# A change to a kernel

A Trainium2 kernel in raw Bass for eight cores. Each change is traced through the code before it is run; then its result is given, and at the end why.

## The inputs

From the reference program:

~~~python
D_MODEL = 1024
BATCH = 8
SEQ = 2048
DEPTH = 2
DEC_BATCH = 128
DEC_SEQ = 8
PAST_LEN = 16384
D_MIX = D_MODEL
D_A = D_MIX // 2
A_HEADS = 8
A_HEAD_DIM = D_A // A_HEADS
CHUNK = 128
D_B = D_MIX // 4
CONV_B = 31
D_C = D_MIX - D_A - D_B
CONV_C = 3
D_IN = 2 * D_A + 2 * D_B + 3 * D_C
D_FF = 4 * D_MODEL
EPS = 1e-6
def setup_inputs(seed: int = 0) -> dict:
    key = jax.random.key(seed)
    ks = jax.random.split(key, 24)
    nrm = lambda k, shp, sc: jax.random.normal(k, shp, jnp.float32) * sc
    return {
        "x_prompt": nrm(ks[0], (BATCH, SEQ, D_MODEL), 1.0),
        "x_sample": nrm(ks[1], (DEC_BATCH, DEC_SEQ, D_MODEL), 1.0),
        "state_conv_b": nrm(ks[2], (DEPTH, DEC_BATCH, CONV_B - 1, D_B), 0.5),
        "state_conv_c": nrm(ks[3], (DEPTH, DEC_BATCH, CONV_C - 1, D_C), 0.5),
        "norm1_g": 1.0 + nrm(ks[4], (DEPTH, D_MODEL), 0.02),
        "w_in": nrm(ks[5], (DEPTH, D_MODEL, D_IN), D_MODEL ** -0.5),
        "a_ln_g": 1.0 + nrm(ks[6], (DEPTH, D_A), 0.02),
        "a_ln_b": nrm(ks[7], (DEPTH, D_A), 0.02),
        "a_ws": nrm(ks[8], (DEPTH, A_HEADS, CHUNK, CHUNK), CHUNK ** -0.5),
        "a_bias": 1.0 + nrm(ks[9], (DEPTH, A_HEADS, CHUNK), 0.02),
        "b_conv_w": nrm(ks[10], (DEPTH, CONV_B, D_B), CONV_B ** -0.5),
        "b_conv_b": nrm(ks[11], (DEPTH, D_B), 0.02),
        "b_ln_g": 1.0 + nrm(ks[12], (DEPTH, D_B), 0.02),
        "b_ln_b": nrm(ks[13], (DEPTH, D_B), 0.02),
        "c_conv_w": nrm(ks[14], (DEPTH, CONV_C, D_C), CONV_C ** -0.5),
        "w_out": nrm(ks[15], (DEPTH, D_MIX, D_MODEL), D_MIX ** -0.5),
        "norm2_g": 1.0 + nrm(ks[16], (DEPTH, D_MODEL), 0.02),
        "w_ff1": nrm(ks[17], (DEPTH, D_MODEL, D_FF), D_MODEL ** -0.5),
        "w_ff2": nrm(ks[18], (DEPTH, D_FF, D_MODEL), D_FF ** -0.5),
        "norm_f_g": 1.0 + nrm(ks[19], (D_MODEL,), 0.02),
    }
~~~

## The kernel

This version passes the check below. Parts that the changes do not touch are left out, as marked.

~~~python
import numpy as np
from contextlib import ExitStack
import concourse.bass as bass
import concourse.mybir as mybir
from concourse.bass_utils import run_bass_kernel_spmd
F32 = mybir.dt.float32
BF16 = mybir.dt.bfloat16
AF = mybir.ActivationFunctionType
ALU = mybir.AluOpType
D = 1024
DA = 512
DB = 256
# ... lines 13 to 44 left out
def halos(m):
    return m + 1 - m // 9
# ... lines 47 to 51 left out
def NC(q):
    return sum(NSEQ[:q])
# ... lines 54 to 58 left out
def b1(k):
    return sum(NBLK * n1u(i) for i in range(k))
def b2(k):
    return sum(2 * NBLK * NTF[i] for i in range(k))
# ... lines 63 to 75 left out
    return max(x for x in range(n1u(k)) if unit1(k, b, x)[1] == j) + 1
def slotuse(t, k):
    return sum(1 for i in range(k + 1) if t < NTF[i])
def piece_of(l, t):
    for k in range(NK):
        if FLY[k] == l and FT0[k] <= t < FT0[k] + NTF[k]:
            return k, t - FT0[k]
def group_of(l, t):
    return 9 * l + t // 2
def last_group(k):
    return group_of(FLY[k], FT0[k] + NTF[k] - 1)
def ending(m):
    for k in range(NK):
        if last_group(k) == m:
            return k
    return None
def early_tiles(k, j):
    t0, n = groups1(k)[j]
    cut = tile0(last_group(k)) - FT0[k]
    return t0, min(t0 + n, cut) - t0
def h2_loads(k, j):
    return sum(1 for i in range(k + 1) if len(groups1(i)) > j and early_tiles(i, j)[1] > 0)
def straight(m):
    return ending(m) is not None
def f1_late(m):
# ... lines 101 to 106 stand in the diff
    u = []
    for b in range(NBLK):
        u += [(k, b, 1, i) for i in range(n1u(k))]
        u += [(k, b, 2, i) for i in range(2 * NTF[k])]
    return u
def place_units():
    at = {}
    np_ = len(POS)
    for k in range(NK - 1):
        (m0, p0), (m1, p1) = WINDOW[k]
        first, last = m0 * np_ + POS.index(p0), m1 * np_ + POS.index(p1)
        ws = [WEIGHT[s % np_] * (1 if s // np_ % 9 == 8 else 2) for s in range(first, last + 1)]
        units = stage_units(k)
        tot, cum, done = sum(ws), 0, 0
        for s, w in zip(range(first, last + 1), ws):
            cum += w
            upto = (cum * len(units) + tot - 1) // tot
            at.setdefault(s, []).extend(units[done:upto])
            done = upto
        assert done == len(units)
    return at
PLACE = place_units()
def units_at(m, pos):
    return PLACE.get(m * len(POS) + POS.index(pos), [])
class Sems:
    pass
def build_nc():
# ... lines 134 to 164 left out
    xf = nc.dram_tensor("xf", [T, D], F32).ap()
# ... lines 166 to 169 left out
    with ExitStack() as es:
        def sb(name, shape, dt):
            return es.enter_context(nc.sbuf_tensor(name, list(shape), dt))
        def sem(name):
            return es.enter_context(nc.semaphore(name))
# ... lines 175 to 178 left out
        h2T = sb("h2T", [128, 6, 8, 128], BF16)
# ... lines 180 to 184 left out
        uv = sb("uv", [128, 2, D], BF16)
        cat = sb("cat", [128, 8, 256], BF16)
        gv = sb("gv", [128, 2, DA], F32)
        G = sb("G", [128, 2, 286], F32)
        CX = sb("CX", [128, 2, 258], F32)
        acc = sb("acc", [128, 2, 256], F32)
        tcp = sb("tcp", [128, 512], F32)
        th = sb("th", [128, 512], F32)
        wsT = sb("wsT", [128, 8, 128], BF16)
        BD = sb("BD", [128, 8, 128], BF16)
        BB = sb("BB", [128, 4, 128], F32)
        ident = sb("ident", [128, 128], F32)
        cA = sb("cA", [128, 128], F32)
        cB = sb("cB", [128, 36], F32)
        GS = sb("GS", [128, 2, NQ, 38], F32)
        CXS = sb("CXS", [128, 2, NQ, 10], F32)
        gfb = sb("gfb", [128, D], F32)
        rlt = sb("rlt", [128, 3 * 384], BF16)
        ident_bf = sb("ident_bf", [128, 128], BF16)
        hst = sb("hst", [128, 256], F32)
        ones_bf = sb("ones_bf", [128, 64], BF16)
        mhalf = sb("mhalf", [128, 2], F32)
        tab = sb("tab", [128, 1], F32)
        nst = sb("nst", [128, 2, 3, 2], F32)
        vst = sb("vst", [128, 2, 10], F32)
# ... lines 210 to 215 stand in the diff
        xnf = xn[:].rearrange("p t d -> p (t d)").bitcast(F32)
        psb = [p[:].bitcast(BF16) for p in ps]
        uT = uv[:, 0, :].rearrange("p (c t) -> p c t", c=4)
        vn = uv[:, 1, :].rearrange("p (t c) -> p t c", t=2)
        h2s = uv[:].rearrange("p t (c n) -> p t c n", c=8)
        yt = tcp[:].rearrange("p (t c) -> p t c", t=2)
        so = cat[:].rearrange("p a b -> p (a b)").bitcast(F32).rearrange("p (s c) -> p s c", s=4)
        Wm = [XF[:, i, :].rearrange("p (h s) -> p h s", h=8) for i in range(2)]
        wsT1 = XF[:, 2, 0:512].bitcast(BF16).rearrange("p (h s) -> p h s", h=8)
        BD1 = XF[:, 2, 512:1024].bitcast(BF16).rearrange("p (h s) -> p h s", h=8)
        BB1 = XF[:, 3, 0:512].rearrange("p (b t) -> p b t", b=4)
        Sel = XF[0:8, 3, 512:640]
        Msk = XF[:, 3, 640:768]
        tmx = [XF[0:8, 4, 0:512], XF[0:8, 4, 512:1024]]
        cstA = XF[:, 5, 0:128]
        cstB = XF[:, 5, 128:256]
        WSL = [wsT, wsT1]
        BDL = [BD, BD1]
        BBL = [BB, BB1]
        def bcw(l, k, c):
            j = l * 62 + k * 2 + c
            return cA[:, j:j + 1]
        def bcb(l, c):
            j = 124 + l * 2 + c
            return cA[:, j:j + 1]
        def blg(l, c):
            return cB[:, l * 2 + c:l * 2 + c + 1]
        def blb(l, c):
            return cB[:, 4 + l * 2 + c:5 + l * 2 + c]
        def ccw(l, k, c):
            j = 8 + l * 6 + k * 2 + c
            return cB[:, j:j + 1]
        def lng(l, b):
            return cB[:, 20 + l * 4 + b:21 + l * 4 + b]
        def lnb(l, b):
            return cB[:, 28 + l * 4 + b:29 + l * 4 + b]
        NCST = 36
        def bank_sp(m, i):
# ... lines 254 to 259 stand in the diff
            return i if m == 0 else 4 + i
        def q3(ap):
            return ap.rearrange("p (q t) -> p q t", q=NQ)
        S = Sems()
        S.cst = sem("cst")
        S.wm = [sem("wm0"), sem("wm1")]
        S.bias = [sem("bias0"), sem("bias1")]
        S.win = [sem("win%d" % i) for i in range(7)]
        S.wout = sem("wout")
        S.w = [sem("w%d" % i) for i in range(4)]
        S.xml = [sem("xml0"), sem("xml1")]
        S.lnl = sem("lnl")
        S.hst = sem("hst")
        S.gfl = sem("gfl")
        S.h2l = [sem("h2l0"), sem("h2l1")]
        S.gb = [sem("gb0"), sem("gb1")]
        S.xfl = [sem("xfl%d" % i) for i in range(6)]
        S.setl = sem("setl")
        S.xms = [sem("xms0"), sem("xms1")]
        S.hds = sem("hds")
        S.xfs = [sem("xfs%d" % i) for i in range(6)]
        S.spill = sem("spill")
        S.sto = sem("sto")
        S.stp = sem("stp")
        S.ovs = sem("ovs")
        S.consts = sem("consts")
        S.selm = sem("selm")
        S.tril = sem("tril")
        S.p_cst = sem("p_cst")
        S.d_cst = sem("d_cst")
        S.p_ws = sem("p_ws")
        S.a_ws = sem("a_ws")
        S.p_sel = sem("p_sel")
        S.a_sel = sem("a_sel")
        S.p_bd = sem("p_bd")
        S.d_bd = sem("d_bd")
        S.p_rs = sem("p_rs")
        S.d_bb = sem("d_bb")
        S.p_hl = sem("p_hl")
        S.a_hl = sem("a_hl")
        S.a_sq = sem("a_sq")
        S.o_ne = sem("o_ne")
        S.o_rs = sem("o_rs")
        S.d_xn = sem("d_xn")
        S.p_nt = sem("p_nt")
        S.a_nv = sem("a_nv")
        S.p_c = sem("p_c")
        S.p_g = sem("p_g")
        S.p_x = sem("p_x")
        S.p_a = sem("p_a")
        S.p_v = sem("p_v")
        S.p_u = sem("p_u")
        S.p_b = sem("p_b")
        S.p_sp = sem("p_sp")
        S.a_tcp = sem("a_tcp")
        S.a_th = sem("a_th")
        S.a_gv = sem("a_gv")
        S.a_u = sem("a_u")
        S.d_cxh = sem("d_cxh")
        S.d_cx = sem("d_cx")
        S.d_gh = sem("d_gh")
        S.d_g = sem("d_g")
        S.d_cc = sem("d_cc")
        S.d_yc = sem("d_yc")
        S.d_vs = sem("d_vs")
        S.o_vr = sem("o_vr")
        S.d_vn = sem("d_vn")
        S.d_vo = sem("d_vo")
# ... lines 328 to 333 stand in the diff
        S.d_yt = sem("d_yt")
        S.p_yb = sem("p_yb")
        S.a_yb = sem("a_yb")
        S.p_wo = sem("p_wo")
        S.d_wo = sem("d_wo")
        S.a_sc = sem("a_sc")
        S.p_st = sem("p_st")
        S.a_st = sem("a_st")
        S.p_sp8 = sem("p_sp8")
        S.a_sp8 = sem("a_sp8")
        S.p_f1 = sem("p_f1")
        S.a_rl = sem("a_rl")
        S.a_f = sem("a_f")
        S.p_f2 = sem("p_f2")
        S.d_x = sem("d_x")
        S.a_zs = sem("a_zs")
        S.o_ze = sem("o_ze")
        S.o_zr = sem("o_zr")
        S.d_y = sem("d_y")
        NHL = 5
        NSS = 5
        def hl_of(m):
            i = m % 9 - m // 9
            return i if 0 <= i < NHL else None
        def hl_count(m):
            return sum(1 for i in range(m) if hl_of(i) is not None)
# ... lines 360 to 362 left out
        def sync_engine(sp):
            def load_x(m):
# ... lines 365 to 371 left out
                if ly(m) == 0:
                    src = xin
                else:
                    src = xf
# ... lines 376 to 378 left out
                sp.dma_start(out=XM[s][:, 0:n, :], in_=src[t0 * 128:(t0 + n) * 128, :].rearrange("(t p) d -> p t d", p=128)
# ... lines 380 to 394 left out
            def store_x(m):
                s, t0, n = m % 2, tile0(m), nt(m)
                sp.wait_ge(S.d_wo, 2 * TI(m + 1))
# ... lines 398 to 404 left out
            def load_h2(k, j):
# ... lines 406 to 410 left out
                sp.dma_start(out=h2T[:, t0:t0 + n, :, :].rearrange("p t c n -> p t (c n)"),
                             in_=hd[FLY[k]][FT0[k] + t0:FT0[k] + t0 + n].rearrange("t p f -> p t f")).then_inc(S.h2l[j], 16)
            def load_gb(l, i):
                src = [norm1_g, norm2_g][i]
                sp.dma_start(out=gb[i][:], in_=src[l:l + 1, :].partition_broadcast(128)).then_inc(S.gb[i], 16)
# ... lines 416 to 536 left out
        def tensor_engine(pe):
# ... lines 538 to 562 left out
            def a3(m):
# ... lines 564 to 567 left out
                if m > 1:
                    pe.wait_ge(S.d_wo, 2 * TI(m))
# ... lines 570 to 586 left out
            def au(m, j):
# ... lines 588 to 591 left out
                else:
                    pe.wait_ge(S.d_g, 1)
# ... lines 594 to 636 left out
            def n2(m):
                pe.wait_ge(S.d_wo, 2 * TI(m + 1))
                pe.wait_ge(S.d_yt, TI(m + 1))
                if m + 1 < NM:
                    pe.wait_ge(S.d_g, m + 2)
                if m == 0:
                    pe.wait_ge(S.a_nv, NC(qn1(1) + 1))
                if isamp(m):
                    pe.wait_ge(S.a_st, NSS * (ly(m) + 1))
                norm_t(qn2(m), NB2)
            def hist(m):
                i = hl_of(m)
                if i is None:
                    return
                n = hl_count(m)
                pe.wait_ge(S.hst, 16 * (n + 1))
                pe.wait_ge(S.a_nv, NC(qn1(m + 1) + 1))
                r = 120 if i < 4 else 32
                for c in range(2):
                    ins = pe.transpose(ps[4][:, c * 128:c * 128 + r], hst[0:r, c * 128:(c + 1) * 128], ident[0:r, 0:r])
                ins.then_inc(S.p_hl, 1)
            def prompt_states(m):
                l = ly(m)
                if m + 1 < NM:
                    pe.wait_ge(S.a_nv, NC(qn1(m + 1) + 1))
                pe.wait_ge(S.d_yc, m + 1)
                for c in range(2):
                    ins = pe.transpose(ps[4][0:30, c * 128:(c + 1) * 128], G[:, c, 256:286], ident[:])
                ins.then_inc(S.p_sp8, 1)
                pe.wait_ge(S.a_sp8, 2 * l + 1)
# ... lines 667 to 674 stand in the diff
                    pe.wait_ge(S.a_nv, NC(qn1(m + 1) + 1))
                else:
                    pe.wait_ge(S.a_u, 2 * NM)
                for tt in range(nt(m)):
                    for c in range(2):
                        ins = pe.transpose(ps[bank_c1(m)][:, tt * 256 + c * 128:tt * 256 + (c + 1) * 128], acc[:, c, tt * 128:(tt + 1) * 128], ident[:])
                    ins.then_inc(S.p_ct, 1)
            def c2(m):
# ... lines 683 to 689 stand in the diff
                    pe.wait_ge(S.a_sp8, 2 * (ly(m) + 1))
                for c in range(2):
                    for tt in range(nt(m)):
                        ins = pe.transpose(ps[bank_c2(m)][:, c * n + tt * 128:c * n + (tt + 1) * 128], yt[:, tt, c * 128:(c + 1) * 128], ident[:])
                    ins.then_inc(S.p_yb, 1)
            def wo(m):
                pe.wait_ge(S.wout, 64 * (ly(m) + 1))
                pe.wait_ge(S.d_yc, m + 1)
                pe.wait_ge(S.d_ya, 2 * (m + 1))
                pe.wait_ge(S.a_yb, 2 * (m + 1))
                for tt in range(nt(m)):
                    for half in range(2):
                        if tt == 0 and half == 1 and 0 < m < NM - 1:
                            pe.wait_ge(S.a_th, m + 2)
                        if tt == 1 and half == 0 and 0 < m < NM - 1:
                            pe.wait_ge(S.d_g, m + 2)
                        for k in range(8):
                            ins = pe.matmul(ps[bank_wo(m, 2 * tt + half)][:], lhsT=cat[:, k, tt * 128:(tt + 1) * 128],
                                            rhs=Wout[:, k, half * 512:(half + 1) * 512], start=(k == 0), stop=(k == 7))
                        ins.then_inc(S.p_wo, 1)
            def states(m):
                n = NSS * ly(m)
                pe.wait_ge(S.a_sc, 4 * (ly(m) + 1))
                pe.wait_ge(S.d_yt, TI(m + 1))
                if m + 1 < NM:
                    pe.wait_ge(S.d_g, m + 2)
                for s4 in range(4):
                    if s4 >= 2:
                        pe.wait_ge(S.a_st, n + s4 - 1)
                    for c in range(2):
                        ins = pe.transpose(ps[6 + s4 % 2][0:120, c * 128:(c + 1) * 128], [tcp, th][c][:, s4 * 120:(s4 + 1) * 120], ident[:])
                    ins.then_inc(S.p_st, 1)
                pe.wait_ge(S.a_st, n + 3)
                for c in range(2):
                    ins = pe.transpose(ps[6][0:32, c * 128:(c + 1) * 128], [tcp, th][c][:, 480:512], ident[:])
                ins.then_inc(S.p_st, 1)
            def setup(l):
                if l > 0:
                    pe.wait_ge(S.d_bd, 2 * l)
                    pe.wait_ge(S.d_bb, 4 * l)
                    pe.wait_ge(S.a_sel, 2 * l)
                pe.wait_ge(S.tril, l + 1)
                for hg in range(2):
                    for j in range(4):
                        ins = pe.transpose(ps[2 + hg][:, j * 128:(j + 1) * 128], Wm[l][:, hg * 4 + j, :], ident[:])
                    ins.then_inc(S.p_ws, 1)
                pe.wait_ge(S.selm, 1)
                pe.wait_ge(S.d_cst, 3)
# ... lines 738 to 743 left out
                for hg in range(2):
                    pe.wait_ge(S.a_ws, 2 * l + hg + 1)
                    pe.wait_ge(S.a_sel, 2 * l + hg + 1)
# ... lines 747 to 755 left out
            def f1(k, b, i):
                u = b1(k) + b * n1u(k) + i
                uh, j, hc = unit1(k, b, i)
                t0, n_t = groups1(k)[j]
                if first_use(k, b, i):
                    pe.wait_ge(S.w[uh], 32 * (k * NBLK + b + 1))
                if b == 0 and uh == 0 and hc == 0:
                    if h2_loads(k, j) > 0:
                        pe.wait_ge(S.h2l[j], 16 * h2_loads(k, j))
                    if j == len(groups1(k)) - 1:
                        pe.wait_ge(S.a_nv, NC(qn2(last_group(k)) + 1))
                if u >= 2:
                    pe.wait_ge(S.a_rl, u - 1)
                else:
                    pe.wait_ge(S.d_wo, 4)
                n = 128 * n_t
                for c in range(8):
                    ins = pe.matmul(ps[u % 2][:, 0:n], lhsT=W[uh][:, c, hc % 4 * 128:(hc % 4 + 1) * 128], rhs=h2T[:, t0:t0 + n_t, c, :],
                                    start=(c == 0), stop=(c == 7))
                ins.then_inc(S.p_f1, 1)
            def f2(k, b, i):
                u = b2(k) + b * 2 * NTF[k] + i
                half, t = i // NTF[k], i % NTF[k]
                if t == 0:
                    pe.wait_ge(S.w[2 + half], 32 * (k * NBLK + b + 1))
                pe.wait_ge(S.a_f, b1(k) + b * n1u(k) + squares_for(k, b, t))
                if u >= 2:
# ... lines 783 to 788 stand in the diff
                ins.then_inc(S.p_f2, 1)
            def units(us):
                for (k, b, kind, i) in us:
                    if kind == 1:
                        f1(k, b, i)
                    else:
                        f2(k, b, i)
            NB1, NB2 = [7, 4], [6, 7]
            pe.wait_ge(S.consts, 4)
            pe.wait_ge(S.cst, 16 * 7)
            pe.transpose(ps[0][:, 0:128], cstA, ident[:]).then_inc(S.p_cst, 1)
            pe.transpose(ps[1][:, 0:NCST], cstB[0:NCST, :], ident[0:NCST, 0:NCST]).then_inc(S.p_cst, 1)
            n1(0)
            a1(0)
            a2(0)
            for m in range(NM):
                if m == 0:
                    setup(0)
                a3(m)
                units(units_at(m, "A3"))
# ... lines 809 to 814 stand in the diff
                units(units_at(m, "N2"))
                av(m, 0)
                units(units_at(m, "A5"))
                if nt(m) == 2:
                    av(m, 1)
                units(units_at(m, "A6"))
                au(m, 0)
                units(units_at(m, "A7"))
                au(m, 1)
                units(units_at(m, "A8"))
# ... lines 825 to 830 stand in the diff
                units(units_at(m, "N1"))
                if m + 1 < NM:
                    a1(m + 1)
                units(units_at(m, "A1"))
                if m + 1 < NM:
                    a2(m + 1)
                units(units_at(m, "A2"))
                hist(m)
                if isamp(m):
                    prompt_states(m)
                units(units_at(m, "K"))
                c1(m)
                units(units_at(m, "C1"))
                c2(m)
                units(units_at(m, "C2"))
                wo(m)
                if isamp(m):
                    states(m)
                units(units_at(m, "D"))
            units(units_at(NM, "A3"))
            units(units_at(NM, "A4"))
            n2(NM - 1)
            units(units_at(NM, "N2"))
            units(stage_units(NK - 1))
        def scalar_engine(act):
            def norm_sq(m, q):
                if q > 0:
                    act.wait_ge(S.p_nt, NC(q))
                for tt in range(nt(m)):
                    if q == qn2(m):
                        act.wait_ge(S.d_wo, 2 * TI(m) + 2 * tt + 2)
                    ins = act.activation(out=xn[:, tt, :], in_=XM[m % 2][:, tt, :], func=AF.Square, scale=1.0 / 32.0,
# ... lines 863 to 867 left out
            def n1v(m):
                if m > 0:
                    act.wait_ge(S.p_b, m)
                for tt in range(nt(m)):
                    act.wait_ge(S.p_nt, NC(qn1(m)) + tt + 1)
                    act.activation(out=hT[:, :, tt * 128:(tt + 1) * 128], in_=psb[[7, 4][tt]].rearrange("p (c n) -> p c n", c=8),
                                   func=AF.Copy).then_inc(S.a_nv, 1)
# ... lines 875 to 878 left out
            def n2v(m):
# ... lines 880 to 885 left out
                for tt in range(nt(m)):
                    act.wait_ge(S.p_nt, NC(qn2(m)) + tt + 1)
                    dst = h2s[:, tt, :, :] if k is None else h2T[:, tile0(m) - FT0[k] + tt, :, :]
                    act.activation(out=dst, in_=psb[6 + tt].rearrange("p (c n) -> p c n", c=8), func=AF.Copy
                                   ).then_inc(S.a_nv, 1)
            def a2(m):
# ... lines 892 to 895 left out
                act.activation(out=th[:, :n], in_=ps[5][:, :n], func=AF.Tanh, scale=0.5).then_inc(S.a_th, 1)
            def a3(m):
# ... lines 898 to 904 left out
                act.activation(out=tcp[:, :n], in_=ps[4][:, :n], func=AF.Copy).then_inc(S.a_tcp, 1)
# ... lines 906 to 919 left out
            def hist(m):
# ... lines 921 to 924 left out
                for c in range(2):
                    if i < 4:
                        act.activation(out=GS[:, c, i * 4:(i + 1) * 4, 0:30],
                                       in_=ps[4][:, c * 128:c * 128 + 120].rearrange("p (q t) -> p q t", q=4), func=AF.Copy,
                                       scale=2.0).then_inc(S.a_hl, 1)
                    else:
                        act.activation(out=CXS[:, c, :, 0:2], in_=q3(ps[4][:, c * 128:c * 128 + 32]), func=AF.Copy).then_inc(S.a_hl, 1)
            def c2(m):
# ... lines 933 to 939 left out
                for c in range(2):
                    act.activation(out=cat[:, 4 + c, :n], in_=ps[bank_c2(m)][:, c * n:(c + 1) * n], func=AF.Silu, scale=blg(ly(m), c),
                                   bias=blb(ly(m), c)).then_inc(S.a_yb, 1)
            def prompt_states(m):
# ... lines 944 to 946 left out
                act.activation(out=xnf[0:30, 0:256], in_=ps[4][0:30, 0:256], func=AF.Copy, scale=0.5).then_inc(S.a_sp8, 1)
                act.wait_ge(S.p_sp8, 2 * l + 2)
                act.activation(out=xnf[0:2, 256:512], in_=ps[4][0:2, 0:256], func=AF.Copy).then_inc(S.a_sp8, 1)
            def states(m):
                n = NSS * ly(m)
                act.wait_ge(S.p_yb, 2 * (m + 1))
                act.wait_ge(S.d_g, min(m + 2, NM))
                act.wait_ge(S.d_cx, m + 1)
                act.wait_ge(S.p_wo, 2 * TI(m + 1))
                for c in range(2):
                    act.activation(out=q3([tcp, th][c][:, 0:480]), in_=GS[:, c, :, 8:38], func=AF.Copy).then_inc(S.a_sc, 1)
                    act.activation(out=q3([tcp, th][c][:, 480:512]), in_=CXS[:, c, :, 8:10], func=AF.Copy).then_inc(S.a_sc, 1)
                for s4 in range(4):
                    act.wait_ge(S.p_st, n + s4 + 1)
                    act.activation(out=so[0:120, s4, :], in_=ps[6 + s4 % 2][0:120, 0:256], func=AF.Copy, scale=0.5
                                   ).then_inc(S.a_st, 1)
                act.wait_ge(S.p_st, n + 5)
                act.activation(out=hst[0:32, :], in_=ps[6][0:32, 0:256], func=AF.Copy).then_inc(S.a_st, 1)
            def setup(l):
                for hg in range(2):
                    act.wait_ge(S.p_ws, 2 * l + hg + 1)
                    act.activation(out=WSL[l][:, hg * 4:(hg + 1) * 4, :], in_=ps[2 + hg][:].rearrange("p (c t) -> p c t", c=4),
                                   func=AF.Copy).then_inc(S.a_ws, 1)
                for hg in range(2):
# ... lines 971 to 973 left out
                    act.activation(out=tmx[hg], in_=ps[hg][0:8, :], func=AF.Copy).then_inc(S.a_sel, 1)
# ... lines 975 to 984 left out
                    square(k, b, i - 1)
                if i == n1u(k) - 1:
                    square(k, b, i)
            def square(k, b, i):
                u = b1(k) + b * n1u(k) + i
                uh, j, hc = unit1(k, b, i)
                t0, n_t = groups1(k)[j]
                if uh == 0 and hc == 0 and k + b > 0:
                    pk, pb = (k, b - 1) if b > 0 else (k - 1, NBLK - 1)
                    act.wait_ge(S.p_f2, b2(pk) + (pb * 2 + 1) * NTF[pk] + min(t0 + n_t, NTF[pk]))
                act.wait_ge(S.a_rl, u + 1)
                act.activation(out=aT[:, hc, t0 * 128:(t0 + n_t) * 128], in_=rl[u % 3][:, :128 * n_t], func=AF.Square).then_inc(S.a_f, 1)
            def final_sq(k, t):
                z = finals(k, t)
                act.wait_ge(S.d_x, b2(k) + 7 * NTF[k] + t + 1)
                act.wait_ge(S.a_f, b1(k + 1))
                if z >= 1:
                    act.wait_ge(S.a_zs, z)
                if z >= 2:
                    act.wait_ge(S.o_zr, z - 1)
                act.activation(out=junk[:], in_=XF[:, t, :], func=AF.Square, scale=1.0 / 32.0, accum_out=fst[:, z % 2, 0:1]
                               ).then_inc(S.a_zs, 1)
            def units(us):
                for (k, b, kind, i) in us:
                    if kind == 1:
# ... lines 1010 to 1018 stand in the diff
                a3(m)
                units(units_at(m, "A3"))
                if m == 0:
                    setup(1)
                units(units_at(m, "A4"))
                late = m > 0 and straight(m - 1) and f1_late(m - 1)
                if m > 0 and not late:
                    n2v(m - 1)
                units(units_at(m, "N2"))
                if late:
                    n2v(m - 1)
                av(m, 0)
                units(units_at(m, "A5"))
                if nt(m) == 2:
                    av(m, 1)
                units(units_at(m, "A6"))
                au(m, 0)
                units(units_at(m, "A7"))
                au(m, 1)
                if m + 1 < NM:
                    n1s(m + 1)
                units(units_at(m, "A8"))
                units(units_at(m, "A9"))
                units(units_at(m, "B"))
                if m + 1 < NM:
                    n1v(m + 1)
                units(units_at(m, "N1"))
                if m + 1 < NM:
                    a2(m + 1)
                units(units_at(m, "A1"))
                units(units_at(m, "A2"))
                hist(m)
                if isamp(m):
                    prompt_states(m)
                units(units_at(m, "K"))
                units(units_at(m, "C1"))
                c2(m)
                units(units_at(m, "C2"))
                if isamp(m):
                    states(m)
                units(units_at(m, "D"))
                n2s(m)
            units(units_at(NM, "A3"))
            units(units_at(NM, "A4"))
            n2v(NM - 1)
            units(units_at(NM, "N2"))
            units(stage_units(NK - 1))
        def vector_engine(dve):
            taps = [0]
# ... lines 1068 to 1075 stand in the diff
                    src, dst = G[:, c, k:k + n], acc[:, c, :n]
                if i == 0:
                    dve.wait_ge(S.d_g, m + 1)
                    if isamp(m):
                        dve.wait_ge(S.a_hl, 2 * hl_count(m))
                    else:
# ... lines 1082 to 1097 stand in the diff
                for tt in range(nt(m)):
                    dve.scalar_tensor_tensor(out=xn[:, tt, :], in0=XM[m % 2][:, tt, :], scalar=nst[:, q % 2, 2, tt:tt + 1], in1=gb[i][:],
                                             op0=ALU.mult, op1=ALU.mult).then_inc(S.d_xn, 1)
            def cx(m):
                n = 128 * nt(m)
                if isamp(m):
                    pass
                elif m % 9 == 0:
                    dve.memset(CX[:, :, 0:2], 0.0).then_inc(S.d_cxh, 1)
                else:
                    dve.wait_ge(S.d_cx, m)
                    dve.tensor_copy(out=CX[:, :, 0:2], in_=CX[:, :, 256:258]).then_inc(S.d_cxh, 1)
                dve.wait_ge(S.p_x, m + 1)
                dve.wait_ge(S.a_tcp, m + 1)
                if isamp(m):
                    for c in range(2):
                        ins = dve.tensor_tensor(out=CXS[:, c, :, 2:10], in0=q3(ps[5][:, c * n:(c + 1) * n]),
                                                in1=q3(tcp[:, c * n:(c + 1) * n]), op=ALU.mult)
                else:
                    if m == 9:
                        dve.wait_ge(S.p_sp8, 2)
                    dve.wait_ge(S.d_cxh, halos(m))
                    ins = dve.tensor_tensor(out=CX[:, :, 2:258], in0=ps[5][:].rearrange("p (c t) -> p c t", c=2),
                                            in1=tcp[:].rearrange("p (c t) -> p c t", c=2), op=ALU.mult)
                ins.then_inc(S.d_cx, 1)
            def glu(m):
# ... lines 1124 to 1126 left out
                elif m % 9 == 0:
                    dve.memset(G[:, :, 0:30], 0.0).then_inc(S.d_gh, 1)
                else:
                    dve.wait_ge(S.d_g, m)
                    dve.tensor_copy(out=G[:, :, 0:30], in_=G[:, :, 256:286]).then_inc(S.d_gh, 1)
                dve.wait_ge(S.p_a, m + 1)
                dve.wait_ge(S.a_th, m + 1)
                if isamp(m):
                    for c in range(2):
                        ins = dve.scalar_tensor_tensor(out=GS[:, c, :, 30:38], in0=q3(th[:, c * n:(c + 1) * n]), scalar=1.0,
                                                       in1=q3(ps[6][:, c * n:(c + 1) * n]), op0=ALU.add, op1=ALU.mult)
                else:
                    if m == 9:
                        dve.wait_ge(S.p_sp8, 2)
                    dve.wait_ge(S.d_gh, halos(m))
                    ins = dve.scalar_tensor_tensor(out=G[:, :, 30:286], in0=th[:].rearrange("p (c t) -> p c t", c=2), scalar=1.0,
                                                   in1=ps[6][:].rearrange("p (c t) -> p c t", c=2), op0=ALU.add, op1=ALU.mult)
                ins.then_inc(S.d_g, 1)
            def vstat(m, tt):
# ... lines 1146 to 1151 left out
                dve.tensor_scalar(out=vst[:, tt, 8:9], in0=vst[:, tt, 7:8], scalar1=EPS, scalar2=None, op0=ALU.add).then_inc(S.d_vs, 1)
            def convc(m, k):
                l = ly(m)
                n = 128 * nt(m)
                if k == 0:
# ... lines 1157 to 1159 left out
                    else:
                        dve.wait_ge(S.d_cxh, halos(m))
                    dve.wait_ge(S.d_g, m + 1)
                    if m == 9:
                        dve.wait_ge(S.p_st, NSS)
                for c in range(2):
                    i = 6 * m + 2 * k + c
                    if isamp(m):
                        src, dst = CXS[:, c, :, k:k + 8], q3(accC[:, c, :n])
                    else:
                        src, dst = CX[:, c, k:k + n], accC[:, c, :n]
                    if k == 0:
                        ins = dve.tensor_scalar(out=dst, in0=src, scalar1=ccw(l, 0, c), scalar2=None, op0=ALU.mult)
                    else:
                        dve.wait_ge(S.d_cc, i - 1)
                        ins = dve.scalar_tensor_tensor(out=dst, in0=src, scalar=ccw(l, k, c), in1=dst, op0=ALU.mult, op1=ALU.add)
                    ins.then_inc(S.d_cc, 1)
            def vnorm(m):
                for tt in range(nt(m)):
# ... lines 1179 to 1183 left out
                    dve.tensor_scalar(out=vn[:, tt, :], in0=gv[:, tt, :], scalar1=vst[:, tt, 6:7], scalar2=vst[:, tt, 9:10],
                                      op0=ALU.subtract, op1=ALU.mult).then_inc(S.d_vn, 1)
                if isamp(m):
                    l = ly(m)
                    x = XM[m % 2][:, 1, :]
                    dve.tensor_scalar(out=gv[:, 1, :], in0=gv[:, 0, :], scalar1=vst[:, 0, 6:7], scalar2=vst[:, 0, 9:10],
                                      op0=ALU.subtract, op1=ALU.mult).then_inc(S.d_vo, 1)
                    dve.wait_ge(S.lnl, 32 * (l + 1))
                    dve.wait_ge(S.d_vo, 3 * l + 1)
                    dve.tensor_tensor(out=gv[:, 1, :], in0=gv[:, 1, :], in1=x[:, 0:512], op=ALU.mult).then_inc(S.d_vo, 1)
                    dve.wait_ge(S.d_vo, 3 * l + 2)
                    dve.tensor_tensor(out=gv[:, 1, :], in0=gv[:, 1, :], in1=x[:, 512:1024], op=ALU.add).then_inc(S.d_vo, 1)
            def yc(m):
# ... lines 1197 to 1203 left out
                dve.tensor_tensor(out=cat[:, 6:8, :n], in0=ps[4][:, 0:2 * n].rearrange("p (c t) -> p c t", c=2), in1=accC[:, :, :n],
                                  op=ALU.mult).then_inc(S.d_yc, 1)
            def ya(m, i):
# ... lines 1207 to 1216 left out
                for blk in (2 * i, 2 * i + 1):
# ... lines 1218 to 1224 left out
                    dve.scalar_tensor_tensor(out=z, in0=z, scalar=lng(l, blk), in1=bs, op0=ALU.mult, op1=ALU.add).then_inc(S.d_mix, 1)
                dve.wait_ge(S.d_mix, 4 * m + 2 * i + 2)
                dve.tensor_tensor(out=cat[:, 2 * i:2 * i + 2, :n], in0=p[:].rearrange("p (c t) -> p c t", c=2)[:, :, :n],
                                  in1=uT[:, 2 * i:2 * i + 2, :n], op=ALU.mult).then_inc(S.d_ya, 1)
            def ystat(m):
# ... lines 1230 to 1237 left out
                dve.tensor_scalar(out=yst[:, 0:n, 8], in0=yst[:, 0:n, 7], scalar1=EPS, scalar2=None, op0=ALU.add).then_inc(S.d_ys, 1)
            def ynorm(m):
                dve.wait_ge(S.o_yr, m + 1)
                dve.wait_ge(S.d_cx, m + 1)
                for tt in range(nt(m)):
                    dve.tensor_scalar(out=yt[:, tt, :], in0=ps[bank_c1(m)][:, tt * 256:(tt + 1) * 256], scalar1=yst[:, tt, 6:7],
                                      scalar2=yst[:, tt, 9:10], op0=ALU.subtract, op1=ALU.mult).then_inc(S.d_yt, 1)
            def wo(m):
                for tt in range(nt(m)):
                    for half in range(2):
# ... lines 1248 to 1250 left out
                        dve.tensor_tensor(out=x, in0=ps[bank_wo(m, 2 * tt + half)][:], in1=x, op=ALU.add).then_inc(S.d_wo, 1)
            def setup(l):
                for hg in range(2):
                    dve.wait_ge(S.p_bd, 2 * l + hg + 1)
                    dve.tensor_tensor(out=BDL[l][:, hg * 4:(hg + 1) * 4, :], in0=ps[2 + hg][:].rearrange("p (c t) -> p c t", c=4),
                                      in1=Msk.unsqueeze(1).broadcast_to([128, 4, 128]), op=ALU.mult).then_inc(S.d_bd, 1)
                dve.wait_ge(S.p_rs, l + 1)
                dve.wait_ge(S.bias[l], 128)
                for blk in range(4):
                    dve.scalar_tensor_tensor(out=BBL[l][:, blk, :], in0=ps[0][:, blk * 128:(blk + 1) * 128], scalar=lnb(l, blk),
                                             in1=BBL[l][:, blk, :], op0=ALU.mult, op1=ALU.add).then_inc(S.d_bb, 1)
            def f2(k, b, i):
# ... lines 1263 to 1270 left out
                dve.tensor_tensor(out=x, in0=ps[2 + u % 2][:], in1=x, op=ALU.add).then_inc(S.d_x, 1)
            def final(k, t):
# ... lines 1273 to 1275 left out
                dve.scalar_tensor_tensor(out=XF[:, t, :], in0=XF[:, t, :], scalar=fst[:, z % 2, 2:3], in1=gfb[:], op0=ALU.mult,
                                         op1=ALU.mult).then_inc(S.d_y, 1)
            def units(us, m, fill=4):
                for (k, b, kind, i) in us:
                    if kind == 2:
                        f2(k, b, i)
                        if FLY[k] == L - 1 and b == NBLK - 1:
                            if i > NTF[k]:
                                final(k, i - NTF[k] - 1)
                            if i == 2 * NTF[k] - 1:
                                final(k, NTF[k] - 1)
                    if m is not None:
                        some_taps(m, 3 if kind == 1 else 1)
                if m is not None and not us:
                    some_taps(m, fill)
            def first_group():
                some_taps(0, 9)
                setup(0)
                some_taps(0, 8)
                cx(0)
                some_taps(0, 12)
                setup(1)
                some_taps(0, 3)
                vstat(0, 0)
                vstat(0, 1)
                for k in range(3):
                    convc(0, k)
                vnorm(0)
                some_taps(0, 6)
                yc(0)
# ... lines 1306 to 1311 stand in the diff
                ynorm(0)
                glu(1)
                some_taps(1, 12)
                wo(0)
                some_taps(1, 6)
            norm_x(0, qn1(0), 0)
            dve.wait_ge(S.p_cst, 1)
            dve.tensor_scalar(out=cA[:, 0:124], in0=ps[0][:, 0:124], scalar1=0.5, scalar2=None, op0=ALU.mult).then_inc(S.d_cst, 1)
            dve.tensor_copy(out=cA[:, 124:128], in_=ps[0][:, 124:128]).then_inc(S.d_cst, 1)
            dve.wait_ge(S.p_cst, 2)
            dve.tensor_copy(out=cB[:, 0:NCST], in_=ps[1][:, 0:NCST]).then_inc(S.d_cst, 1)
            dve.wait_ge(S.d_cst, 3)
            glu(0)
            for m in range(NM):
                if m == 0:
                    first_group()
                    continue
# ... lines 1329 to 1334 stand in the diff
                vstat(m, 0)
                units(units_at(m, "A5"), m)
                if nt(m) == 2:
                    vstat(m, 1)
                units(units_at(m, "A6"), m)
                convc(m, 1)
                units(units_at(m, "A7"), m)
                vnorm(m)
                convc(m, 2)
                units(units_at(m, "A8"), m)
                yc(m)
                units(units_at(m, "A9"), m)
                if m + 1 < NM:
                    norm_x(m + 1, qn1(m + 1), 0)
                units(units_at(m, "B"), None if m + 1 < NM else m)
                ya(m, 0)
                units(units_at(m, "N1"), m, 0)
                ya(m, 1)
                for pos in ("A1", "A2"):
                    units(units_at(m, pos), m)
                units(units_at(m, "K"), m)
                some_taps(m, 62)
                nx = m + 1 if m + 1 < NM else None
                if m + 1 < NM:
                    glu(m + 1)
                ystat(m)
# ... lines 1361 to 1376 left out
        def gpsimd_engine(pool):
# ... lines 1378 to 1388 left out
            def load_w(B, j):
# ... lines 1390 to 1393 left out
                for kh in range(2):
                    r = kh * 512
                    if j < 2:
                        src = w_ff1[l, r:r + 512, b * 1024 + j * 512:b * 1024 + (j + 1) * 512]
                    else:
                        src = w_ff2[l, b * 1024 + r:b * 1024 + r + 512, (j - 2) * 512:(j - 1) * 512]
                    pool.dma_start(out=W[j][:, kh * 4:(kh + 1) * 4, :], in_=src.rearrange("(k p) n -> p k n", p=128)).then_inc(S.w[j], 16)
            def norm(q, n):
                pool.wait_ge(S.a_sq, q + 1)
                s = nst[:, q % 2]
                pool.tensor_scalar(out=s[:, 1, 0:n], in0=s[:, 0, 0:n], scalar1=EPS, scalar2=None, op0=ALU.add).then_inc(S.o_ne, 1)
# ... lines 1405 to 1414 left out
            def final(k, t):
# ... lines 1416 to 1420 left out
                pool.tensor_scalar(out=s[:, 1:2], in0=s[:, 0:1], scalar1=EPS, scalar2=None, op0=ALU.add).then_inc(S.o_ze, 1)
# ... lines 1422 to 1439 left out
            pool.memset(ident[:], 0.0).then_inc(S.consts, 1)
            pool.memset(mhalf[:], -0.5).then_inc(S.consts, 1)
            pool.wait_ge(S.consts, 2)
            pool.affine_select(out=ident[:], in_=ident[:], pattern=[[-1, 128]], compare_op=ALU.not_equal, fill=1.0, base=0,
# ... lines 1444 to 1446 left out
            pool.tensor_copy(out=ident_bf[:], in_=ident[:]).then_inc(S.consts, 1)
# ... lines 1448 to 1451 left out
            for t in range(NQ):
                pool.tensor_copy(out=Sel[:, t * 8:(t + 1) * 8], in_=ident[0:8, 0:8])
# ... lines 1454 to 1533 left out
~~~

## The check

Each version is built for the chip and then run in the instruction-level simulator with its race detector on. The run must end, and the outputs must be finite and agree with the reference within bounds. A version can fail by a data race, a semaphore race, a deadlock, NaN or inf, wrong values, a read of memory that it has not written, or a refusal by the build. The simulator fills memory that was never written with NaN and refuses most reads of bytes that still belong to an earlier tile.

## Change 1, to the kernel above

~~~diff
--- before.py
+++ after.py
@@ -101,6 +101,10 @@
     return any(u[0] < ending(m) and u[2] == 1 for u in units_at(m + 1, "N2"))
 def kept(m):
     return sum(1 for i in range(m + 1) if ending(i) is None)
+def pe_taps(m):
+    return 8 if m < 2 else 0
+def dve_taps(m):
+    return sum(2 * (31 - pe_taps(i)) for i in range(m))
 def finals(k, t):
     return sum(NTF[i] for i in range(k) if FLY[i] == L - 1) + t
 def stage_units(k):
@@ -210,6 +214,7 @@
         yst = sb("yst", [128, 2, 10], F32)
         fst = sb("fst", [128, 2, 3], F32)
         ps = [es.enter_context(nc.psum_tensor("ps%d" % i, [128, 512], F32)) for i in range(8)]
+        dg = [h2T[:, 2 + i // 4, i % 4 * 2:i % 4 * 2 + 2, :].rearrange("p c n -> p (c n)").bitcast(F32) for i in range(16)]
         rl = [rlt[:, i * 384:(i + 1) * 384] for i in range(3)]
         junk = rlt[:, 0:D]
         accC = th[:].rearrange("p (c t) -> p c t", c=2)
@@ -254,6 +259,8 @@
             return (2 if m == 0 else 5) + i
         def bank_c1(m):
             return 0 if m == 0 else 7
+        def bank_tap(m):
+            return 1 if m == 0 else 3
         def bank_c2(m):
             return 1 if m == 0 else 4
         def bank_wo(m, i):
@@ -328,6 +335,9 @@
         S.d_mix = sem("d_mix")
         S.d_ya = sem("d_ya")
         S.d_tap = sem("d_tap")
+        S.a_dg = sem("a_dg")
+        S.p_tap = sem("p_tap")
+        S.d_cmb = sem("d_cmb")
         S.p_ct = sem("p_ct")
         S.d_ys = sem("d_ys")
         S.o_yr = sem("o_yr")
@@ -667,8 +677,23 @@
                 for c in range(2):
                     ins = pe.transpose(ps[4][0:2, c * 128:(c + 1) * 128], CX[:, c, 256:258], ident[:])
                 ins.then_inc(S.p_sp8, 1)
+            def taps(m):
+                pe.wait_ge(S.a_dg, 16)
+                pe.wait_ge(S.d_g, m + 1)
+                pe.wait_ge(S.d_gh, halos(m))
+                if m == 0:
+                    pe.wait_ge(S.a_sel, 4)
+                else:
+                    pe.wait_ge(S.d_wo, 4)
+                for c in range(2):
+                    for k in range(8):
+                        ins = pe.matmul(ps[bank_tap(m)][:, c * 256:(c + 1) * 256], lhsT=dg[2 * k + c], rhs=G[:, c, k:k + 256],
+                                        start=(k == 0), stop=(k == 7))
+                ins.then_inc(S.p_tap, 1)
             def c1(m):
-                pe.wait_ge(S.d_tap, 62 * (m + 1))
+                pe.wait_ge(S.d_tap, dve_taps(m + 1))
+                if pe_taps(m) > 0:
+                    pe.wait_ge(S.d_cmb, m + 1)
                 if m == 0:
                     pe.wait_ge(S.d_bb, 8)
                 elif m + 1 < NM:
@@ -683,7 +708,7 @@
                 n = 128 * nt(m)
                 pe.wait_ge(S.d_yt, TI(m + 1))
                 if m == 0:
-                    pe.wait_ge(S.a_sel, 4)
+                    pe.wait_ge(S.d_cmb, 1)
                 elif hl_of(m) is not None:
                     pe.wait_ge(S.a_hl, 2 * (hl_count(m) + 1))
                 if isamp(m):
@@ -783,6 +808,7 @@
                     pe.wait_ge(S.d_x, u - 1)
                 else:
                     pe.wait_ge(S.d_wo, 4)
+                    pe.wait_ge(S.d_cmb, 2)
                 for c in range(8):
                     ins = pe.matmul(ps[2 + u % 2][:], lhsT=aT[:, c, t * 128:(t + 1) * 128], rhs=W[2 + half][:, c, :], start=(c == 0),
                                     stop=(c == 7))
@@ -809,6 +835,8 @@
                 a4(m)
                 if m == 0:
                     setup(1)
+                if m == 1:
+                    taps(1)
                 units(units_at(m, "A4"))
                 if m > 0:
                     n2(m - 1)
@@ -825,6 +853,8 @@
                 a9(m)
                 units(units_at(m, "A9"))
                 spatial(m)
+                if m == 0:
+                    taps(0)
                 units(units_at(m, "B"))
                 if m + 1 < NM:
                     n1(m + 1)
@@ -1010,9 +1040,15 @@
                         f1(k, b, i)
                     elif FLY[k] == L - 1 and b == NBLK - 1 and i >= NTF[k]:
                         final_sq(k, i - NTF[k])
+            def diag(i0, i1):
+                act.wait_ge(S.d_cst, 1)
+                for i in range(i0, i1):
+                    act.activation(out=dg[i], in_=ident[:], func=AF.Copy, scale=bcw(0, i // 2, i % 2)).then_inc(S.a_dg, 1)
             n1s(0)
             n1v(0)
+            diag(0, 8)
             a2(0)
+            diag(8, 16)
             for m in range(NM):
                 if m == 0:
                     setup(0)
@@ -1068,8 +1104,8 @@
             def tap(m):
                 l = ly(m)
                 n = 128 * nt(m)
-                i = taps[0] - 62 * m
-                k, c = i // 2, i % 2
+                i = taps[0] - dve_taps(m)
+                k, c = pe_taps(m) + i // 2, i % 2
                 if isamp(m):
                     src, dst = GS[:, c, :, k:k + 8], q3(acc[:, c, :n])
                 else:
@@ -1082,16 +1118,21 @@
                         dve.wait_ge(S.d_gh, halos(m))
                     if m > 0:
                         dve.wait_ge(S.p_ct, TI(m))
-                if k == 0:
-                    ins = dve.tensor_scalar(out=dst, in0=src, scalar1=bcw(l, 0, c), scalar2=bcb(l, c), op0=ALU.mult, op1=ALU.add)
+                if k == pe_taps(m):
+                    ins = dve.tensor_scalar(out=dst, in0=src, scalar1=bcw(l, k, c), scalar2=bcb(l, c), op0=ALU.mult, op1=ALU.add)
                 else:
                     dve.wait_ge(S.d_tap, taps[0] - 1)
                     ins = dve.scalar_tensor_tensor(out=dst, in0=src, scalar=bcw(l, k, c), in1=dst, op0=ALU.mult, op1=ALU.add)
                 ins.then_inc(S.d_tap, 1)
                 taps[0] += 1
             def some_taps(m, n):
-                for _ in range(min(n, 62 * (m + 1) - taps[0])):
+                for _ in range(min(n, dve_taps(m + 1) - taps[0])):
                     tap(m)
+            def combine(m):
+                dve.wait_ge(S.p_tap, m + 1)
+                dve.wait_ge(S.d_tap, dve_taps(m) + 2)
+                dve.tensor_tensor(out=acc[:].rearrange("p c t -> p (c t)"), in0=ps[bank_tap(m)][:],
+                                  in1=acc[:].rearrange("p c t -> p (c t)"), op=ALU.add).then_inc(S.d_cmb, 1)
             def norm_x(m, q, i):
                 dve.wait_ge(S.o_rs, q + 1)
                 dve.wait_ge(S.gb[i], 16 * (ly(m) + 1))
@@ -1306,6 +1347,7 @@
                 some_taps(0, 4)
                 norm_x(1, qn1(1), 0)
                 some_taps(0, 62)
+                combine(0)
                 ya(0, 0)
                 ystat(0)
                 ya(0, 1)
@@ -1329,6 +1371,8 @@
                 units(units_at(m, "A3"), m, 3)
                 norm_x(m - 1, qn2(m - 1), 1)
                 cx(m)
+                if m == 1:
+                    combine(1)
                 units(units_at(m, "A4"), m, 9)
                 convc(m, 0)
                 units(units_at(m, "N2"), m, 9)
~~~

### Trace

**Step 1. Inventory, in diff order.**
- `pe_taps`, `dve_taps`: 8 PE taps for groups 0 and 1; running totals of DVE taps.
- `dg`: 16 fp32 [128,128] views over `h2T` tiles 2 to 5.
- `bank_tap`: bank 1 for m=0, otherwise 3.
- Semaphores `a_dg`, `p_tap`, `d_cmb`.
- PE `taps(m)`: diagonal matmuls from `G`; `c1` waits on new `d_tap` counts and on `d_cmb`.
- `c2(0)`: `a_sel` 4 becomes `d_cmb` 1. `f2`, first two units: adds `d_cmb` 2.
- PE calls: `taps(1)` after `a4(1)`, `taps(0)` after `spatial(0)`.
- ACT `diag`: writes `dg` from `ident` and `cA`.
- DVE `tap`, `some_taps`: renumbered. `combine(m)`: adds the bank into `acc`.
- DVE calls: `combine(0)` after the last taps of group 0; `combine(1)` after `cx(1)`.

**Step 2. Counts.** `dve_taps(1)` = 2·(31−8) = 46, `dve_taps(2)` = 92, `dve_taps(3)` = 154. For m=0, i runs 0 to 45 and k from 8 to 30. The first k equals `pe_taps(m)`, so `tensor_scalar` adds the bias there. For m=2, `pe_taps` is 0 and k starts at 0 with base 92. PE covers k=0 to 7. Every tap is counted once.

**Step 3. Views and diagonal writes.** `dg[15]` lies at tile 5, chunks 6 and 7: 2·128 bf16 are 512 bytes, or 128 fp32. The 16 views are disjoint and inside the six tiles. `scale=bcw(0, i // 2, i % 2)` takes `cA` columns 0 to 15, and `dg[2 * k + c]` matches that index. Those columns are written by the first `d_cst` increment, for which `diag` waits. That DVE write waits on `p_cst`, and PE waits `S.consts, 4` before its transposes, so `ident` is also ordered. No cycle appears: `p_cst` precedes `n1(0)` on PE.

**Step 4. Does a later `h2T` writer overtake the diagonals?** `taps(1)` is the last reader. If the first piece holds six tiles, tiles 2 and 3 come from group 1, whose `n2(1)` transposes are queued on PE in m=2, after `taps(1)`. The Trainium skill's TensorE page states that matmuls start and complete in program order, so `n2v(1)`'s `p_nt` wait also covers `taps(1)`. The waits in `load_h2` before the DMA are left out, so the spill link itself is unseen. Nothing printed contradicts the order.

**Step 5. PE taps and banks.** Each c forms a group of eight matmuls with `start=(k == 0)`. The c=1 start clears the bank's written bits, but the c=0 group is finished and its data stays. Shapes are 128×128 by 128×256, fp32 on both sides, 512 columns in one bank.

Bank 1: its readers are the `cB` copy, behind `d_cst` 3 in PE's setup, and `tmx[1]`, behind `a_sel` 4. Afterwards `c2(0)` waits `d_cmb` 1, which orders its write behind `combine(0)`.

Bank 3: `taps(1)` waits `d_wo` 4, hence all of `wo(0)`. The next printed user, `f2` unit 1, is behind `d_cmb` 2. Some users of bank 3 are in left-out lines.

**Step 6. Is `G` overwritten while PE reads it?** `taps(0)` reads columns 0 to 262 after `d_g` 1 and `d_gh` 1. `glu(1)` follows `combine(0)` on DVE, and `combine(0)` waits `p_tap` 1. For m=1, `glu(2)` follows `combine(1)`, which waits `p_tap` 2. Closed by `dve.wait_ge(S.p_tap, m + 1)`.

**Step 7. Deadlock?** `combine(0)` needs `taps(0)`, behind `spatial(0)`; `vnorm(0)` and `yc(0)` are earlier on DVE, as is `setup(1)`. `combine(1)` needs `taps(1)`, which needs `glu(1)` and `wo(0)`, both issued earlier on DVE. `c1` needs `d_cmb`, issued earlier than `ystat`. No printed wait closes a cycle.

**Step 8. Does `combine(0)` wait for the values in `acc`?** Group 0 issues 9+8+12+3+6 = 38 taps before `yc(0)`, then 4, then `some_taps(0, 62)` issues min(62, 46−42) = 4. These last ones have indices 42 to 45. Each waits `dve.wait_ge(S.d_tap, taps[0] - 1)`:
- tap 44 waits 43, so taps 0 to 42 are complete;
- tap 45 waits 44, so taps 0 to 43 are complete.

Taps 44 (c=0, k=30) and 45 (c=1, k=30) write both halves of `acc` with no wait behind them. The next DVE instruction is `combine(0)`, with `dve.wait_ge(S.p_tap, m + 1)` and `dve.wait_ge(S.d_tap, dve_taps(m) + 2)`. The second is d_tap ≥ 2, long since met. Only the first two taps are covered by its own value; 46 increments would be required.

Could `p_tap` supply the order? `taps(0)` waits on `a_dg`, `d_g`, `d_gh` and `a_sel`, none of which follows taps 44 and 45. `combine(0)` therefore reads and rewrites all 512 columns of `acc` while those two writes are unordered with it.

**Step 9. Does queue order on VectorE suffice?** The Trainium skill's VectorE page says the pipeline drain does not make a same-engine read-after-write safe without a semaphore: the tail of a tile written by the directly preceding op is measured stale. The kernel follows that throughout: `tap` waits two taps back, exactly the last writer of the same half, and `convc` does the same through `d_cc`. The overlap is thus unordered.

**Step 10. `combine(1)`.** Before it, 12+6 taps are issued, then further taps in `A3`. The wait is d_tap ≥ 46+2 = 48. With at least 18 taps out, the last two have no direct wait in `combine`. `norm_x(0, …)` and `cx(1)` lie between, and `cx(1)` waits `d_cxh` for its own halo copy, issued after these taps, which covers them.

After it, the next `tap` waits only `taps[0] - 1` on `d_tap`, and `combine` increments `d_cmb`, so the tap that reads and writes `acc[:, c]` is not ordered after the combine's write. This is a second unordered pair, in read-after-write and write-after-write.

**Step 11. Weighing.** Arithmetic, operands, banks and the `G` overwrites close on the printed lines. The fault met first is `combine(0)` against taps 44 and 45 on `acc`, independent of schedule, since no semaphore joins them; the pairs after `combine(1)` follow later. Wrong values could accompany it, but the race detector would report the unordered accesses first. The forecast is a data race.

Verdict before the run: it fails with a data race (chance of passing: 5 in 100).

### Result

The version failed with a data race.

~~~text
RaceCondition: Single-core race (core 0)
READ(acc) without proper synchronization with prior op WRITE(acc) which is DVE instruction #83, but this READ is only synchronized with DVE instructions through #82.
Prior Instruction I-14596 : DVE TensorScalarPtr out=[dt.float32@acc_set:[[512, 128], [1, 256]]] in=[dt.float32@G_set+30:[[572, 128], [1, 256]], dt.float32@cA_set+60:[[128, 128], [1, 1]], dt.float32@acc_set:[[512, 128], [1, 256]]] op0=AluOpType.mult reverse0=False op1=AluOpType.add reverse1=False apply_transpose=False is_tensor_scalar_addr=False is_scalar_tensor_tensor=True is_tensor_tensor_scan=False negate_second_output=False  update:S[d_tap]++1
Current Instruction I-14601 : DVE TensorTensor out=[dt.float32@acc_set:[[512, 128], [1, 512]]] in=[dt.float32@ps1_set:[[512, 128], [1, 512]], dt.float32@acc_set:[[512, 128], [1, 512]]] op=AluOpType.add  update:S[d_cmb]++1
~~~

## Trying a fix

Step 8 found this race: I-14596 (DVE #83, `cA` offset 60, `G` offset 30) is tap 44, while `combine(0)`, I-14601, is covered only through #82, tap 43. A repair must await every issued tap. Step 10's return pair needs a wait on `d_cmb`.

~~~diff
--- before.py
+++ after.py
@@ -1131,7 +1131,8 @@
             def combine(m):
                 dve.wait_ge(S.p_tap, m + 1)
-                dve.wait_ge(S.d_tap, dve_taps(m) + 2)
+                dve.wait_ge(S.d_tap, taps[0])
                 dve.tensor_tensor(out=acc[:].rearrange("p c t -> p (c t)"), in0=ps[bank_tap(m)][:],
                                   in1=acc[:].rearrange("p c t -> p (c t)"), op=ALU.add).then_inc(S.d_cmb, 1)
+                dve.wait_ge(S.d_cmb, m + 1)
             def norm_x(m, q, i):
                 dve.wait_ge(S.o_rs, q + 1)
~~~

`taps[0]` is the number of taps issued, 46 at `combine(0)`, so both halves of `acc` are settled before the add. The closing wait orders later taps behind it. Both waits name increments already issued on VectorE, so neither can deadlock. What remains is a second fault in left-out lines: an old `d_tap` total there, or a user of bank 3 or `h2T`. The printed order of those looks sound, so passing is likely. Chance of passing: 83 in 100.

The patched version passed the check.

The run confirms that the patched version, with both waits together, passes; neither hunk was tested alone, and the version was not run on a chip. The patch cures the fault by real ordering and keeps the TensorE taps. After `combine(0)` the closing wait adds more order than needed: the next tap already waits `p_ct`, which follows `c1` and its `d_cmb` wait. It also holds `ya(0, 0)` until the add is complete, which the race does not require.

## Why change 1 failed

The rule comes from the message, and the Trainium skill's VectorE page agrees: a VectorE read after a VectorE write needs synchronization; a wait or an explicit drain gives it. Before the change, a tap read its own half, behind `taps[0] - 1`, and `c1` read all of `acc` behind the full count, 62 per group.

Harm on a chip is unclear: the page measured one intervening DVE op removing staleness, and tap 45 stands between tap 44 and the combine; tap 45's half is read second, an unmeasured case.

The trace in hindsight. The forecast before the run was right, by the real cause. Step 8 decided it and holds: 46 taps issued, a wait met at 2, taps 44 and 45 uncovered.

The second fault of step 10, the tap after `combine(1)` with no wait on `d_cmb`, did not show in the failing run; the patched version closes it with the wait at the end of `combine`. The order of the taps before `combine(1)` was not tested by the failing run, as the detector stopped earlier; the patched version waits for all issued taps there too. Steps 4 and 5 rested partly on left-out lines, the waits of `load_h2` and the other users of bank 3; the passing run raises no complaint there.

To carry over. When an added VectorE instruction reads a whole accumulator built by interleaved updates, compare its wait value with the number of updates issued by then, unless another wait covers the last of them, and check that the next update is ordered after the added write, by its own wait or through another engine's.
